# A change to a kernel

A Trainium2 kernel in Tile. Each change is traced through the code before it is run; then its result is given, and at the end why.

## The inputs

From the reference program:

~~~python
D_MODEL = 1024
BATCH = 1
SEQ = 1024
DEPTH = 2
CTX_LEN = 256
GRID_W = 64
N_MIXERS = 2
N_ATTN_LAYERS = (DEPTH + 1) // 2
N_SSD_LAYERS = DEPTH // 2
EPS = 1e-6
ATTN_HEAD_DIM = 64
ATTN_HEADS = D_MODEL // ATTN_HEAD_DIM
ATTN_KV_HEADS = 4
ATTN_GROUP = ATTN_HEADS // ATTN_KV_HEADS
ATTN_WIDTH = ATTN_HEADS * ATTN_HEAD_DIM
ATTN_KV_WIDTH = ATTN_KV_HEADS * ATTN_HEAD_DIM
ATTN_IN = 2 * ATTN_WIDTH + 2 * ATTN_KV_WIDTH
WINDOW = 128
BLOCK = 128
ROPE_BASE = 10000.0
SSD_WIDTH = 2 * D_MODEL
SSD_HEAD_DIM = 64
SSD_HEADS = SSD_WIDTH // SSD_HEAD_DIM
SSD_GROUPS = 8
SSD_HEADS_PER_GROUP = SSD_HEADS // SSD_GROUPS
SSD_STATE = 128
SSD_CONV = 5
SSD_CHUNK = 128
SSD_CONV_DIM = SSD_WIDTH + 2 * SSD_GROUPS * SSD_STATE
SSD_IN = SSD_WIDTH + SSD_CONV_DIM + 2 * SSD_HEADS
kernel_name = "hybrid_swa_ssd_diffusion_prefix"
_drawn_inputs = setup_inputs
def setup_inputs(seed: int = 0) -> dict:
    key = jax.random.key(seed)
    ks = jax.random.split(key, 20)
    f32 = jnp.float32
    nrm = lambda k, shape, s: jax.random.normal(k, shape, f32) * s
    dt0 = jnp.exp(jax.random.uniform(ks[12], (N_SSD_LAYERS, 2, SSD_HEADS), f32,
                                     math.log(1e-3), math.log(1e-1)))
    return {
        'x': nrm(ks[0], (BATCH, SEQ, D_MODEL), 1.0),
        'c': nrm(ks[1], (BATCH, D_MODEL), 1.0),
        'ctx': nrm(ks[2], (BATCH, CTX_LEN, D_MODEL), 1.0),
        'c_ctx': nrm(ks[3], (D_MODEL,), 1.0),
        'w_ada': nrm(ks[4], (DEPTH, D_MODEL, 3 * D_MODEL), 0.5 * D_MODEL ** -0.5),
        'b_ada': nrm(ks[5], (DEPTH, 3 * D_MODEL), 0.02),
        'attn_w_in': nrm(ks[6], (N_ATTN_LAYERS, D_MODEL, ATTN_IN), D_MODEL ** -0.5),
        'attn_sink': nrm(ks[7], (N_ATTN_LAYERS, ATTN_HEADS), 0.5),
        'attn_w_out': nrm(ks[8], (N_ATTN_LAYERS, ATTN_WIDTH, D_MODEL), ATTN_WIDTH ** -0.5),
        'ssd_w_in': nrm(ks[9], (N_SSD_LAYERS, D_MODEL, SSD_IN), D_MODEL ** -0.5),
        'ssd_conv_w': nrm(ks[10], (N_SSD_LAYERS, SSD_CONV, SSD_CONV_DIM), SSD_CONV ** -0.5),
        'ssd_conv_b': nrm(ks[11], (N_SSD_LAYERS, SSD_CONV_DIM), 0.02),
        'ssd_dt_bias': dt0 + jnp.log(-jnp.expm1(-dt0)),
        'ssd_a_log': jnp.log(jax.random.uniform(ks[13], (N_SSD_LAYERS, 2, SSD_HEADS), f32, 1.0, 16.0)),
        'ssd_d': 1.0 + nrm(ks[14], (N_SSD_LAYERS, SSD_HEADS), 0.1),
        'ssd_norm_w': 1.0 + nrm(ks[15], (N_SSD_LAYERS, SSD_WIDTH), 0.1),
        'ssd_w_out': nrm(ks[16], (N_SSD_LAYERS, SSD_WIDTH, D_MODEL), SSD_WIDTH ** -0.5),
        'final_norm_w': 1.0 + nrm(ks[17], (D_MODEL,), 0.1),
    }
def setup_inputs(seed=0):
    import zlib
    import numpy as np
    out = dict(_drawn_inputs(seed))
    spreads = {}
    factors = {'ctx': 3.868, 'attn_sink': 8.0, 'ssd_conv_b': 6.717, 'ssd_d': 4.949}
    for name, (base, spread) in spreads.items():
        noise = np.random.default_rng([zlib.crc32(name.encode()), seed]).standard_normal(out[name].shape)
        drawn = base * np.exp(spread * noise) if base else spread * noise
        out[name] = __import__('jax').numpy.asarray(drawn.astype(out[name].dtype))
    for name, factor in factors.items():
        out[name] = (out[name] * factor).astype(out[name].dtype)
    return out
~~~

## The kernel

This version passes the check below. Parts that the changes do not touch are left out, as marked.

~~~python
from contextlib import ExitStack
import concourse.bass as bass
import concourse.tile as tile
from concourse import mybir
from concourse._compat import with_exitstack
from concourse.masks import make_identity
F32 = mybir.dt.float32
BF16 = mybir.dt.bfloat16
F32R = mybir.dt.float32r
AF = mybir.ActivationFunctionType
ALU = mybir.AluOpType
PSUM = bass.MemoryType.PSUM
DRAM = bass.MemoryType.DRAM
P = 128
D = 1024
KT = D // P
LAT = 1024
CTX = 256
EPS = 1e-6
NEG = -1.0e30
BIG = 1.0e30
TT = [(0, 512), (512, 512), (1024, 256)]
HEADS = 16
KV = 4
HD = 64
SCALE = HD ** -0.5
G = 8
R = 4
HP = 64
NST = 128
NCH = LAT // P
NCC = CTX // P
SW = 2048
BUFS = dict(
    wr=2, wh=2, wl=2, arow=1, sqt=2, ut=3, ar=2, ah=2, al=2,
    pj=1, S=2, pt=2, pv=1,
    rope_b=2, qf=3, qh=3, ql=2, kHH=2, kLL=2, qs=2, sgt=2, sm=7, mx=2, nm=2, es=2, sums=2, ph=2, pl=2, co=1, ot=2,
    oraw=3, h1=2, wada=2, sqa=1,
    craw=3, cacc512=4, cacc256=1, bT512=2, bT256=1, cT512=3, cth2=2, xn3=3, xn2=1, bn3=3, bn2=1, sz=8, xw=2, hf=2, hb=8, bc=2, M=2, y2=1, y=2, xs=1, uT=2,
    ss=2, sk=2, dg=2, st=2, po=1, pcb=1,
)
NORM_POOL = 2
AHEAD = 1
PLP = ()
PACE = 2
_STOP = None
class Kernel:
    def __init__(self, ctx, tc, a, dump=None):
        self.ctx, self.tc, self.nc, self.a = ctx, tc, tc.nc, a
        self.dump = dump or {}
        self.n = 0
    def pool(self, name, bufs=1, space=None, ctx=None, side=None):
        kw = {} if side is None else {"side": side}
        if space is not None:
            kw["space"] = space
        if space != DRAM:
            kw["reuse_waits"] = "tile"
        return (ctx or self.ctx).enter_context(self.tc.tile_pool(name=name, bufs=bufs, **kw))
    def t(self, pool, shape, dt, tag, bufs=None):
        self.n += 1
        kw = {"bufs": bufs or BUFS.get(tag, 1)}
        return pool.tile(shape, dt, tag=tag, name=f"{tag}_{self.n}", **kw)
    def build(self):
# ... lines 64 to 76 left out
        self.h_d = [[t(self.dr, [P, n], F32, f"h{k}_{i}") for i, (_, n) in enumerate(TT)] for k in range(KT)]
        with ExitStack() as c1:
            self.load_cond(self.pool("cond", ctx=c1))
        self.layer0()
        if _STOP == "attn":
            return
        with ExitStack() as c1:
            self.psA = self.pool("psB", space=PSUM, ctx=c1)
            self.layer1(c1)
    def load_cond(self, p):
        nc, t, cp = self.nc, self.t, self.cp
        cc = t(p, [P, KT, 2], F32, "cc")
        nc.sync.dma_start(cc, self.a["cc"].rearrange("p (k c) -> p k c", k=KT))
        th = t(p, [P, KT, 2], F32, "cth")
        nc.scalar.activation(th, cc, AF.Tanh, scale=0.5)
        nc.vector.tensor_scalar_mul(cc, cc, 0.5)
        cs = t(p, [P, KT, 2], F32, "cs")
        nc.vector.scalar_tensor_tensor(cs, in0=th, scalar=1.0, in1=cc, op0=ALU.add, op1=ALU.mult)
        self.cs = t(cp, [P, KT, 4], F32R, "csr")
        nc.vector.tensor_copy(self.cs[:, :, 0:2], cs)
        nc.vector.tensor_sub(self.cs[:, :, 2:4], cs, self.cs[:, :, 0:2])
        self.bada = t(cp, [P, 2, 24], F32, "bada")
        nc.sync.dma_start(self.bada, self.a["bada"].rearrange("p (l t) -> p l t", l=2))
    def adaln_col(self, layer, n, pool, ps, g=1, raw=None):
        nc, t = self.nc, self.t
        st = {}
        def step(q):
            if q == 0:
                st["ps"] = t(ps, [P, 1024], F32, "S")[:, :512]
            if raw is None:
                w = t(pool, [P, g, 512], F32, "ar")
                nc.sync.dma_start(w, self.a["w_ada"][layer, n, q * g : (q + 1) * g].rearrange("k p c -> p k c"))
            else:
                w = raw[:, q * g : (q + 1) * g]
            h = t(pool, [P, g, 512], F32R, "ah")
            l = t(pool, [P, g, 512], F32R, "al")
            nc.scalar.copy(h, w)
            nc.vector.tensor_sub(l, w, h)
            for x in range(g):
                k = q * g + x
                nc.tensor.matmul(st["ps"][:4], self.cs[:, k, :], h[:, x], start=k == 0, stop=False)
                nc.tensor.matmul(st["ps"][:4], self.cs[:, k, :], l[:, x], start=False, stop=k == KT - 1)
        def fin():
            row = t(pool, [P, 512], F32, "arow")[:4]
            nc.scalar.copy(row, st["ps"][:4])
            mt = t(ps, [P, 512], F32, "pt")
            for j in range(4):
                nc.tensor.transpose(mt[:, 4 * j : 4 * j + 4], row[:, j * P : (j + 1) * P], self.ident[:4, :4])
            m = self.mod[layer][:, n * 4 : n * 4 + 4, :]
            mv = mt[:, :16].rearrange("p (a b) -> p a b", b=4)
            nc.vector.tensor_tensor(m, mv[:, :, 0:2], self.bada[:, layer, n * 4 : n * 4 + 4].unsqueeze(2).broadcast_to([P, 4, 2]), op=ALU.add)
            nc.vector.tensor_tensor(m, mv[:, :, 2:4], m, op=ALU.add)
            if n // 2 == 1:
                nc.vector.tensor_scalar_add(m, m, 1.0)
            if n // 2 == 2 and layer == 0:
                nc.vector.tensor_scalar_mul(m, m, 0.5)
        return [lambda q=q: step(q) for q in range(KT // g)] + [fin]
    def split_w(self, raw, shape, eng=None):
        nc = self.nc
        h = self.t(self.wp, shape, F32R, "wh")
        nc.scalar.copy(h, raw)
        l = self.t(self.wp, shape, F32R, "wl")
        (eng or nc.vector).tensor_tensor(l, raw, h, op=ALU.subtract)
        return h, l
    def load_w(self, src, kt=KT, cols=P, eng=None):
        raw = self.t(self.wp, [P, kt, cols], F32, "wr")
        self.nc.sync.dma_start(raw, src.rearrange("p (k c) -> p k c", k=kt))
        return self.split_w(raw, [P, kt, cols], eng)
    def mm3(self, ps, pairs):
        n = len(pairs)
        for i, (lh, ll, rh, rl) in enumerate(pairs):
            self.nc.tensor.matmul(ps, lh, rh, start=i == 0, stop=False)
            self.nc.tensor.matmul(ps, lh, rl, start=False, stop=False)
            self.nc.tensor.matmul(ps, ll, rh, start=False, stop=i == n - 1)
    def proj(self, pspool, w, i, tag="pj", m=P):
        return self.proj_h(pspool, [w], self.uH, self.uL, i, tag, m)
    def load_halves(self, src, eng=None):
        return [self.load_w(src[:, e * 512 : (e + 1) * 512], 4, eng=eng) for e in range(2)]
    def proj_h(self, pspool, ws, rH, rL, i, tag="pj", m=P):
        n = TT[i][1]
        e = KT // len(ws)
        ps = self.t(pspool, [P, 1024 if tag == "S" else 512], F32, tag)
        self.mm3(ps[:m, :n], [(ws[k // e][0][:, k % e, :m], ws[k // e][1][:, k % e, :m], rH[i][:, k, :], rL[i][:, k, :]) for k in range(KT)])
        return ps
    def rstd(self, pool, pspool, sq, n, width):
        nc = self.nc
        ps = self.t(pspool, [P, 512], F32, "pj")
# ... lines 164 to 179 left out
    def alloc_u(self):
        self.uH = [self.t(self.up, [P, KT, n], F32R, f"uH{i}") for i, (_, n) in enumerate(TT)]
        self.uL = [self.t(self.up, [P, KT, n], F32R, f"uL{i}") for i, (_, n) in enumerate(TT)]
    def modulate(self, layer, pool, h, i, n, k):
        nc = self.nc
        c = 0 if i < 2 else 1
        m = self.mod[layer]
        sc, sh = m[:, 8 + k, c : c + 1], m[:, k, c : c + 1]
        uh = self.uH[i][:, k, :]
        nc.scalar.activation(uh, h, AF.Identity, scale=sc, bias=sh)
        nc.vector.tensor_scalar(out=h, in0=h, scalar1=sc, scalar2=sh, op0=ALU.mult, op1=ALU.add)
        eng = nc.gpsimd if k % 4 == 3 else nc.vector
        eng.tensor_tensor(self.uL[i][:, k, :], h, uh, op=ALU.subtract)
    def xin(self, i):
        s, n = TT[i]
        return self.a["xT"][:, s : s + n] if i < 2 else self.a["ctxT"]
    def layer0(self):
        nc, t, a = self.nc, self.t, self.a
        cps = ExitStack()
        BUFS.update(S=1, pj=4)
        self.psA = self.pool("psA", space=PSUM, ctx=cps)
        NB = (LAT + CTX) // P
        self.alloc_u()
        cw = ExitStack()
        self.wp = self.pool("wq", ctx=cw)
        with ExitStack() as c1:
            self.norm0(c1)
        ckv = ExitStack()
        kvp = self.pool("kv", ctx=ckv, side="right")
        self.v = t(kvp, [P, NB, KV, 2 * HD], F32R, "v")
        self.kHH = [t(kvp, [P, LAT + CTX], F32R, f"kHH{j}") for j in range(KV)]
        self.kL = [t(kvp, [P, LAT + CTX], F32R, f"kL{x}") for x in range(KV // 2)]
        self.sel = t(kvp, [R, 2, P], F32, "sel")
        nc.sync.dma_start(self.sel, a["sel"])
        self.mask = t(kvp, [P, 1152], BF16, "mask")
        self.nsink = t(kvp, [P, HEADS], F32, "nsink")
        self.sink = t(kvp, [P, HEADS], F32, "sink")
        with ExitStack() as c1:
            p = self.pool("qp", ctx=c1)
            self.qkvg(p)
        if "u" in self.dump:
            for i, (s, n) in enumerate(TT):
                self.dump_split("u", self.uH[i], self.uL[i], i, n, s)
        cw.close()
        cps.close()
        with ExitStack() as c1:
            BUFS.update(S=2, pj=1)
            self.psA = self.pool("psT", space=PSUM, ctx=c1)
            self.attention(c1)
            BUFS.update(pj=2)
        ckv.close()
    def norm0(self, c0):
        nc, t = self.nc, self.t
        ps = self.psA
        p1 = self.pool("n0", ctx=c0, side="right")
        hs, raws = {}, {}
        def load_x(i):
            n = TT[i][1]
            hs[i] = t(p1, [P, KT, n], F32, f"hin{i}")
            src = self.xin(i).rearrange("(k p) n -> p k n", p=P)
            for e in range(2):
                nc.sync.dma_start(hs[i][:, 4 * e : 4 * e + 4], src[:, 4 * e : 4 * e + 4])
        def load_ada(n):
            raws[n] = t(p1, [P, KT, 512], F32, "wada")
            for e in range(2):
                nc.sync.dma_start(raws[n][:, 4 * e : 4 * e + 4], self.a["w_ada"][0, n, 4 * e : 4 * e + 4].rearrange("k p c -> p k c"))
        def stats(i):
            n = TT[i][1]
            pn = t(ps, [P, 512], F32, "pj")
            for k in range(KT):
                sq = t(p1, [P, n], F32, "sqt")
                nc.scalar.activation(sq, hs[i][:, k], AF.Square)
                nc.tensor.matmul(pn[:, :n], self.ones, sq, start=k == 0, stop=k == KT - 1)
            r = t(p1, [P, n], F32, "sqa")
            nc.scalar.activation(r, pn[:, :n], AF.Sqrt, bias=self.eps, scale=1.0 / D)
            nc.vector.reciprocal(r, r)
            for k in range(KT):
                nc.vector.tensor_mul(hs[i][:, k], hs[i][:, k], r)
        load_x(0)
        for n in (0, 2, 1, 3):
            load_ada(n)
        load_x(1)
        load_x(2)
        stats(0)
        for n in (0, 2, 1, 3):
            for f in self.adaln_col(0, n, p1, ps, 2, raws[n]):
                f()
        for i in range(3):
            if i:
                stats(i)
            for k in range(KT):
                self.modulate(0, p1, hs[i][:, k], i, TT[i][1], k)
    def rope(self, pool, ps, i, out):
        nc = self.nc
        s, n = TT[i]
        b = self.t(pool, [P, 512], F32, "rope_b")
        s -= self.rope_o
        nc.vector.tensor_mul(out, ps, self.cos[:, s : s + n])
        nc.vector.stream_shuffle(b, ps, mask=[(j + 16) % 32 for j in range(32)])
        nc.gpsimd.tensor_tensor(b, b, self.sin[:, s : s + n], op=ALU.mult)
        nc.vector.tensor_add(out, out, b)
    def load_rope(self, p, s, n):
        self.rope_o = s
        self.cos = self.t(p, [P, n], F32, "cos")
        self.sin = self.t(p, [P, n], F32, "sin")
        self.nc.sync.dma_start(self.cos, self.a["cos"][:, s : s + n])
        self.nc.sync.dma_start(self.sin, self.a["sin"][:, s : s + n])
# ... lines 287 to 300 left out
    def q_step(self, p, w, x, i):
        nc = self.nc
        h, l = self.qk(p, self.proj_h(self.psA, w, self.uH, self.uL, i), i)
        z = (x // 2) % 2
        for e in range(2):
            nc.sync.dma_start(self.q_d[x // 2][i][2 * (x % 2) + e, z], h[e * HD : (e + 1) * HD, :].bitcast(F32))
            nc.sync.dma_start(self.q_d[x // 2][i][2 * (x % 2) + e, 1 - z], l[e * HD : (e + 1) * HD, :].bitcast(F32))
# ... lines 308 to 310 left out
        pj = self.proj_h(self.psA, w, self.uH, self.uL, i)
# ... lines 312 to 315 left out
    def qkvg(self, p):
        nc, t, a = self.nc, self.t, self.a
        ps = self.psA
# ... lines 319 to 323 left out
        NB = (LAT + CTX) // P
# ... lines 325 to 328 left out
        for layer, n in [(0, 4), (0, 5)] + [(1, n) for n in range(6)]:
            ada += self.adaln_col(layer, n, p, ps)
        def fill(m):
            for f in ada[:m]:
                f()
            del ada[:m]
# ... lines 335 to 365 left out
    def att_front(self, p, x, i, j, b):
        nc, t = self.nc, self.t
        ps = self.psA
# ... lines 369 to 380 left out
        W = len(kb) * P
# ... lines 382 to 384 left out
        for r in range(R):
            S = t(ps, [P, 1024], F32, "S")
# ... lines 387 to 405 left out
        ps = self.psA
# ... lines 407 to 433 left out
        oh = oH[i][:, 2 * j : 2 * j + 2, o : o + P]
        nc.scalar.copy(oh, ot)
        nc.gpsimd.tensor_tensor(oL[i][:, 2 * j : 2 * j + 2, o : o + P], ot, oh, op=ALU.subtract)
    def attention(self, c0):
        nc, t, a = self.nc, self.t, self.a
        ps = self.psA
        p = self.pool("att", ctx=c0)
        BUFS.update(wr=2, wh=3, wl=3)
# ... lines 442 to 447 left out
        def q1(x):
            self.q_step(pq, self.load_halves(a["wq"][x], nc.gpsimd), x, 1)
        def g1(x):
            self.g_step(pq, self.load_halves(a["wg"][x], nc.gpsimd), x, 1)
        def out_steps(i):
            s, n = TT[i]
            c = 0 if i < 2 else 1
            st = {}
            def one(m):
                p = self.po
                w = self.load_halves(a["wo"][m], nc.gpsimd)
                h1 = t(p, [P, n], F32, "h1")
                nc.sync.dma_start(h1, self.xin(i)[m * P : (m + 1) * P, :])
                pj = self.proj_h(ps, w, oH, oL, i, "S" if i == 1 and m % 3 else "pj")
                nc.vector.scalar_tensor_tensor(h1, in0=pj[:, :n], scalar=self.mod[0][:, 16 + m, c : c + 1], in1=h1, op0=ALU.mult, op1=ALU.add)
                nc.sync.dma_start(self.h_d[m][i], h1)
                if m == 0:
                    st["acc"] = t(p, [P, n], F32, "sqa")
                    nc.scalar.activation(st["acc"], h1, AF.Square)
                else:
                    sq = t(p, [P, n], F32, "ut")
                    nc.scalar.activation(sq, h1, AF.Square)
                    nc.gpsimd.tensor_tensor(st["acc"], st["acc"], sq, op=ALU.add)
            def fin():
                p = self.po
                r = self.rstd(p, ps, st["acc"], n, D)
                self.uH[i] = t(self.up, [P, KT, n], F32R, f"uH{i}")
                self.uL[i] = t(self.up, [P, KT, n], F32R, f"uL{i}")
                for k in range(KT):
                    h = t(p, [P, n], F32, "h1")
                    nc.sync.dma_start(h, self.h_d[k][i])
                    nc.vector.tensor_mul(h, h, r)
                    self.modulate(1, p, h, i, n, k)
            return [lambda m=m: one(m) for m in range(KT)] + [fin]
        pr = [lambda x=x: q1(x) for x in range(8)] + [lambda x=x: g1(x) for x in range(8)]
        fill = {2: pr[:5], 0: pr[5:], 1: out_steps(2) + out_steps(0)}
# ... lines 484 to 503 left out
                with self.tc.high_priority(offset=-300), self.tc.issue_after(self.last[max(-len(self.last), -PACE)]):
                    fl[done[i]]()
                done[i] += 1
        for f in out_steps(1):
            f()
        BUFS.update(wr=2, wh=2, wl=2)
        if "u1" in self.dump:
            for i, (s, n) in enumerate(TT):
                self.dump_split("u1", self.uH[i], self.uL[i], i, n, s)
    def layer1(self, c0):
        with ExitStack() as c1:
            self.ssd(c1)
        with ExitStack() as c1:
            self.wp = self.pool("wso", ctx=c1)
            self.ssd_out1(self.pool("out1", ctx=c1))
    def ssd_consts(self, p, c0):
        nc, t, a = self.nc, self.t, self.a
        ps = self.psA
        T = LAT + CTX
        NT = NCH + NCC
        dr = self.dr
        self.cw = t(p, [P, 32, 5], F32, "cw")
# ... lines 526 to 541 left out
        self.eal = t(p, [P, 64, NT], F32, "eal")
        self.acs_d = t(dr, [64, LAT], F32, "acs")
        eal_d = t(dr, [1, 64, NT], F32, "eald")
        with ExitStack() as c1:
            q = self.pool("dtp", ctx=c1)
            wr = t(q, [P, KT, 64], F32, "wdt")
            nc.sync.dma_start(wr, a["w_dt"].rearrange("p (k c) -> p k c", k=KT))
            wh = t(q, [P, KT, 64], F32R, "wdth")
            nc.scalar.copy(wh, wr)
            wl = t(q, [P, KT, 64], F32R, "wdtl")
            nc.vector.tensor_sub(wl, wr, wh)
            db = t(q, [64, 1], F32, "db")
            nc.sync.dma_start(db, a["dt_bias"])
            al = t(q, [64, 1], F32, "al")
            nc.sync.dma_start(al, a["a_log"])
            nc.scalar.activation(al, al, AF.Exp)
            nc.vector.tensor_scalar_mul(al, al, -1.0)
            dt = t(q, [64, T], F32, "dt")
            for i, (s, n) in enumerate(TT):
                pj = self.proj(ps, (wh, wl), i, m=64)
                nc.scalar.activation(dt[:, s : s + n], pj[:64, :n], AF.Identity, bias=db)
            w1 = t(q, [64, T], F32, "w1")
            w2 = t(q, [64, T], F32, "w2")
            w3 = t(q, [64, T], F32, "w3")
            nc.vector.scalar_tensor_tensor(w1, in0=dt, scalar=-1.0, in1=dt, op0=ALU.mult, op1=ALU.min)
            nc.scalar.activation(w1, w1, AF.Exp)
            nc.vector.tensor_scalar_add(w2, w1, 1.0)
# ... lines 569 to 572 left out
            nc.vector.tensor_mul(w1, w1, w3)
            nc.vector.tensor_add(w1, w1, w2)
            nc.vector.scalar_tensor_tensor(dt, in0=dt, scalar=0.0, in1=w1, op0=ALU.max, op1=ALU.add)
            ln = t(q, [64, T], F32, "ln")
            nc.vector.tensor_scalar_max(ln, dt, 1.0e-38)
            nc.scalar.activation(ln, ln, AF.Ln)
            da = w1
            nc.vector.tensor_scalar(out=da, in0=dt, scalar1=al, scalar2=None, op0=ALU.mult)
            keep = w2
            nc.vector.memset(keep, 1.0)
            kv = keep.rearrange("p (c n) -> p c n", n=P)
            nc.vector.memset(kv[:32, :, 0:1], 0.0)
            nc.vector.memset(kv[32:, :, P - 1 : P], 0.0)
            acs = w3
            nc.vector.tensor_tensor_scan(out=acs[:32], data0=keep[:32], data1=da[:32], initial=0.0, op0=ALU.mult, op1=ALU.add)
            nc.vector.tensor_tensor_scan(out=acs[32:, ::-1], data0=keep[32:, ::-1], data1=da[32:, ::-1], initial=0.0, op0=ALU.mult, op1=ALU.add)
            nc.sync.dma_start(self.acs_d, acs[:, :LAT])
            av = acs.rearrange("p (c n) -> p c n", n=P)
            tot = t(q, [64, NT], F32, "tot")
            nc.vector.tensor_copy(tot[:32], av[:32, :, P - 1])
            nc.vector.tensor_copy(tot[32:], av[32:, :, 0])
            et = t(q, [64, NT], F32, "et")
            nc.scalar.activation(et, tot, AF.Exp)
            nc.sync.dma_start(eal_d[0], et)
            nc.sync.dma_start(self.eal, eal_d.broadcast_to([P, 64, NT]))
            nc.vector.tensor_sub(ln, ln, acs)
            dd = w1
            nc.vector.tensor_sub(dd.rearrange("p (c n) -> p c n", n=P), tot.unsqueeze(2).broadcast_to([64, NT, P]), av)
            nc.scalar.activation(dd, dd, AF.Exp)
            nc.vector.tensor_mul(dd, dd, dt)
            nc.scalar.activation(acs, acs, AF.Exp)
            for c in range(NT):
                sl = slice(c * P, (c + 1) * P)
                pt = t(ps, [P, 512], F32, "pt")
                nc.tensor.transpose(pt[:, 0:64], dd[:, sl], self.ident[:64, :64])
                nc.scalar.copy(self.dtdec[:, c, :], pt[:, 0:64])
# ... lines 609 to 613 left out
                    nc.scalar.copy(self.vf[:, c, :], pt[:, 128:160])
                    nc.vector.tensor_sub(self.dl[:, c, :], pt[:, 160:192], self.vf[:, c, :])
                    nc.scalar.copy(self.dtb[:, c, :], pt[:, 224:256])
    def conv(self, p, ps, x, tts, pout, tag, use=None):
        nc, t = self.nc, self.t
        w = self.load_w(self.a["w_x"][x])
        raws, outs = {}, {}
        def taps(i):
            n = TT[i][1]
            raw = raws[i]
            acc = t(pout, [P, n], F32, f"{tag}{n}")
            nc.scalar.activation(acc, raw[:, 2 : 2 + n], AF.Identity, scale=self.cw[:, x, 2:3], bias=self.cb[:, x : x + 1])
            for j in (0, 1, 3, 4):
                nc.vector.scalar_tensor_tensor(acc, in0=raw[:, j : j + n], scalar=self.cw[:, x, j : j + 1], in1=acc, op0=ALU.mult, op1=ALU.add)
            th = t(p, [P, 512], F32, "cth2")[:, :n]
            nc.scalar.activation(th, acc, AF.Tanh)
            nc.vector.scalar_tensor_tensor(acc, in0=th, scalar=1.0, in1=acc, op0=ALU.add, op1=ALU.mult)
            outs[i] = acc
            if use is not None:
                use(i, acc)
        for i in tts:
            n = TT[i][1]
            raw = raws[i] = t(p, [P, 516], F32, "craw")
            pj = self.proj(ps, w, i)
            nc.scalar.copy(raw[:, 2 : 2 + n], pj[:, :n])
            if i != 1:
                nc.gpsimd.memset(raw[:, 0:2], 0.0)
            else:
                nc.gpsimd.tensor_copy(raw[:, 0:2], raws[0][:, 512:514])
                nc.gpsimd.tensor_copy(raws[0][:, 514:516], raw[:, 2:4])
            if i != 0:
                nc.gpsimd.memset(raw[:, 2 + n : 4 + n], 0.0)
                if i == 1:
                    taps(0)
                taps(i)
        return outs
    def ssd(self, c0):
        nc, t, a = self.nc, self.t, self.a
        ps = self.psA
        self.uN_d = [t(self.dr, [2, P, P * NCH], F32, f"uN{g}") for g in range(G)]
        self.wp = self.pool("ws", ctx=c0)
        self.ssd_consts(self.pool("ssdc", ctx=c0), c0)
        cf = ExitStack()
        pf = self.pool("front", ctx=cf, side="right")
        p = self.pool("scan", ctx=c0)
        GR = [(0, 4), (4, 4), (8, 2)]
        def toknat(dst, o):
            def use(i, acc):
                m = GR[i][1]
                pt = t(ps, [P, 512], F32, "pt")
                for x in range(m):
                    nc.tensor.transpose(pt[:, x * P : (x + 1) * P], acc[:, x * P : (x + 1) * P], self.ident)
                nc.scalar.copy(dst[i][:, :, o : o + P], pt[:, : m * P].rearrange("p (c n) -> p c n", n=P))
            return use
        def front(g):
            tts = (2, 0, 1) if g == 0 else (0, 1, 2)
            xn = [t(p, [P, m, R * HP], F32, f"xn{min(m, 3)}") for _, m in GR]
# ... lines 671 to 687 left out
        def scan(g, xn, bn, bT, cT, szs):
            X = lambda c: xn[c // 4][:, c % 4, :]
            B = lambda c: bn[c // 4][:, c % 4, :]
            def hd(d):
                return slice(32 * d + 4 * g, 32 * d + 4 * g + 4)
            def state(c, d):
                xw = t(p, [P, R, HP], F32, "xw")
                nc.gpsimd.tensor_tensor(xw, X(c).rearrange("p (r h) -> p r h", r=R),
                                        self.dtdec[:, c, hd(d)].unsqueeze(2).broadcast_to([P, R, HP]), op=ALU.mult)
                st = t(ps, [P, 256], F32, "st")
                nc.tensor.matmul(st, B(c), xw.rearrange("p r h -> p (r h)"), start=True, stop=True)
                return st
            def step(h, c, d, tag):
                st = state(c, d)
                hn = t(p, [P, R, HP], F32, tag)
                nc.gpsimd.tensor_tensor(hn, h, self.eal[:, hd(d), c].unsqueeze(2).broadcast_to([P, R, HP]), op=ALU.mult)
                nc.vector.tensor_add(hn, hn, st.rearrange("p (r h) -> p r h", r=R))
                return hn
            hs = []
            for d in range(2):
                first, second = (8, 9) if d == 0 else (9, 8)
                st = state(first, d)
                h = t(p, [P, R, HP], F32, "hf")
                nc.scalar.copy(h, st.rearrange("p (r h) -> p r h", r=R))
                hs.append(step(h, second, d, "hf" if d == 0 else "hb"))
            hb = {NCH - 1: hs[1]}
# ... lines 714 to 716 left out
            for c in range(NCH):
                cs = slice(c * P, (c + 1) * P)
                ch = slice(c % 4 * P, (c % 4 + 1) * P)
                bc = t(p, [P, 2, R, P], F32, "bc")
                for d in range(2):
                    nc.sync.dma_start(bc[:, d], self.acs_d[hd(d), cs].unsqueeze(0).broadcast_to([P, R, P]))
                nc.gpsimd.affine_select(out=bc[:, 0], in_=bc[:, 0], pattern=[[0, R], [1, P]], compare_op=ALU.is_ge, fill=BIG, base=0, channel_multiplier=-1)
                nc.gpsimd.affine_select(out=bc[:, 1], in_=bc[:, 1], pattern=[[0, R], [-1, P]], compare_op=ALU.is_gt, fill=BIG, base=0, channel_multiplier=1)
                M = t(p, [P, R, P], F32, "M")
                for r in range(R):
                    hr = 4 * g + r
                    nc.vector.scalar_tensor_tensor(M[:, r], in0=bc[:, 1, r], scalar=self.dl[:, c, hr : hr + 1], in1=bc[:, 0, r], op0=ALU.add, op1=ALU.min)
                    nc.scalar.activation(M[:, r], M[:, r], AF.Exp, bias=self.vf[:, c, hr : hr + 1])
                pcb = t(ps, [P, P], F32, "pcb")
                nc.tensor.matmul(pcb, bT[c // 4][:, ch], cT[c // 4][:, ch], start=True, stop=True)
                nc.vector.tensor_tensor(M, M, pcb.unsqueeze(1).broadcast_to([P, R, P]), op=ALU.mult)
                xs = t(p, [P, R, HP], F32, "xs")
                dg = t(p, [P, 1], F32, "dg")
                nc.vector.tensor_tensor_reduce(out=xs.rearrange("p r h -> p (r h)")[:, :P], in0=pcb, in1=self.ident, scale=1.0, scalar=0.0, op0=ALU.mult, op1=ALU.add, accum_out=dg)
                sk = t(p, [P, R], F32, "sk")
                nc.vector.scalar_tensor_tensor(sk, in0=self.dtb[:, c, 4 * g : 4 * g + 4], scalar=dg, in1=self.dsk[:, 4 * g : 4 * g + 4], op0=ALU.mult, op1=ALU.add)
                po = t(ps, [P, 512], F32, "po")
                nc.tensor.matmul(po[:, :256], cT[c // 4][:, ch], hf.rearrange("p r h -> p (r h)"), start=True, stop=True)
# ... lines 740 to 742 left out
                    nc.tensor.matmul(yd[:, r * HP : (r + 1) * HP], M[:, r], X(c)[:, r * HP : (r + 1) * HP], start=True, stop=True)
                if c < NCH - 1:
                    hf = step(hf, c, 0, "hf")
                y2 = t(p, [P, 2, R, HP], F32, "y2")
                nc.vector.tensor_tensor(y2, po.rearrange("p (d r h) -> p d r h", d=2, r=R),
                                        self.eacs[:, c, :].rearrange("p (d q) -> p d q", d=2)[:, :, 4 * g : 4 * g + 4].unsqueeze(3).broadcast_to([P, 2, R, HP]), op=ALU.mult)
                y = t(p, [P, R, HP], F32, "y")
                nc.gpsimd.tensor_tensor(xs, X(c).rearrange("p (r h) -> p r h", r=R), sk.unsqueeze(2).broadcast_to([P, R, HP]), op=ALU.mult)
                nc.gpsimd.tensor_tensor(y, y2[:, 0], y2[:, 1], op=ALU.add)
                nc.gpsimd.tensor_tensor(y, y, xs, op=ALU.add)
                nc.vector.tensor_add(y, y, yd.rearrange("p (r h) -> p r h", r=R))
                yf = y.rearrange("p r h -> p (r h)")
                nc.vector.tensor_mul(yf, yf, szs[c])
                ss = t(p, [P, 1], F32, "ss")
                nc.scalar.activation(y2[:, 0].rearrange("p r h -> p (r h)"), yf, AF.Square, scale=1.0 / 16.0, accum_out=ss)
                nc.gpsimd.tensor_scalar(out=ss, in0=ss, scalar1=4.0 * EPS, scalar2=None, op0=ALU.add)
                nc.gpsimd.tensor_tensor(ss, ss, self.half, op=ALU.pow)
                nc.vector.tensor_scalar_mul(yf, yf, ss)
                pt = t(ps, [P, 512], F32, "pt")
                uT = t(p, [P, 2, P], F32, "uT")
                for e in range(2):
                    nc.tensor.transpose(pt[:, e * P : (e + 1) * P], yf[:, e * P : (e + 1) * P], self.ident)
                    nc.scalar.activation(uT[:, e], pt[:, e * P : (e + 1) * P], AF.Copy, scale=self.nw[:, 2 * g + e : 2 * g + e + 1])
# ... lines 766 to 772 left out
        self.ssd_out0(po)
    def out_tail(self, p, i, h2, fw, st):
        nc, t, a = self.nc, self.t, self.a
        pn = t(self.psA, [P, 512], F32, "pj")
        nc.tensor.matmul(pn, self.ones, st, start=True, stop=True)
        r = t(p, [P, 512], F32, "sqa")
        nc.scalar.activation(r, pn, AF.Sqrt, bias=self.eps, scale=1.0 / D)
# ... lines 780 to 791 left out
    def out_split(self, p, uH, uL, k, i):
        nc = self.nc
        o = self.t(p, [P, 512], F32, "oraw")
        nc.sync.dma_start(o, self.uN_d[k // 2][k % 2, :, 512 * i : 512 * i + 512])
        nc.scalar.copy(uH[k // 8][:, k % 8, :], o)
        nc.vector.tensor_sub(uL[k // 8][:, k % 8, :], o, uH[k // 8][:, k % 8, :])
    def ssd_out0(self, p):
        nc, t, a = self.nc, self.t, self.a
        ps = self.psA
# ... lines 801 to 803 left out
        uL = [t(self.up, [P, KT, 512], F32R, f"uL{e}") for e in range(2)]
# ... lines 805 to 827 left out
    def ssd_out1(self, p):
        nc, t, a = self.nc, self.t, self.a
        ps = self.psA
        uH = [t(p, [P, KT, 512], F32R, f"oH{e}") for e in range(2)]
        uL = [t(p, [P, KT, 512], F32R, f"oL{e}") for e in range(2)]
        for k in range(16):
            self.out_split(p, uH, uL, k, 1)
        acc = t(p, [P, 512], F32, "sqa")
        h2 = []
        for m in range(KT):
            w = [self.load_w(a["w_so"][m, e]) for e in range(2)]
            h = t(p, [P, 512], F32, "h2", bufs=KT)
            nc.sync.dma_start(h, self.h_d[m][1])
            pj = t(ps, [P, 512], F32, "pj")
            self.mm3(pj, [(w[k // 8][0][:, k % 8, :], w[k // 8][1][:, k % 8, :], uH[k // 8][:, k % 8, :], uL[k // 8][:, k % 8, :]) for k in range(16)])
            nc.vector.scalar_tensor_tensor(h, in0=pj, scalar=self.mod[1][:, 16 + m, 0:1], in1=h, op0=ALU.mult, op1=ALU.add)
            self.out_stats(p, h, m, acc)
            h2.append(h)
        self.out_tail(p, 1, h2, self.fw, acc)
# ... lines 847 to 855 left out
def body(ctx, tc, a, dump=None):
    k = Kernel(ctx, tc, a, dump)
    k.build()
# ... lines 859 to 875 left out
    def tiles(w, cols=P):
        k, n = w.shape
        return np.ascontiguousarray(w.reshape(k // P, P, n // cols, cols).transpose(2, 1, 0, 3)).reshape(n // cols, P, -1)
# ... lines 879 to 891 left out
    d["wo"] = tiles(i["attn_w_out"][0][perm])
# ... lines 893 to 908 left out
    d["w_dt"] = tiles(w[:, SW + 4096 :], 64)[0]
# ... lines 910 to 918 left out
def kernel(**inputs):
# ... lines 920 to 924 left out
    a = {n: nc.dram_tensor(n, x.shape, mybir.dt.from_np(x.dtype), kind="ExternalInput").ap() for n, x in arrays.items()}
    a["out"] = nc.dram_tensor("out", (D, LAT), F32, kind="ExternalOutput").ap()
# ... lines 927 to 930 left out
OPTS=dict(schedule_with_timeline_sim=True)
~~~

## The check

Each version is built for the chip and then run in the instruction-level simulator with its race detector on. The run must end, and the outputs must be finite and agree with the reference within bounds. A version can fail by a data race, a semaphore race, a deadlock, NaN or inf, wrong values, a read of memory that it has not written, or a refusal by the build. The simulator fills memory that was never written with NaN and refuses most reads of bytes that still belong to an earlier tile. Tile gives a tile its slot at its first write; tiles of one tag take their slots in the order in which the code first writes them, while other ready work may be reordered; a deadlock over slots is found when the kernel is built.

## Change 1, to the kernel above

~~~diff
--- before.py
+++ after.py
@@ -180,16 +180,15 @@
     def alloc_u(self):
         self.uH = [self.t(self.up, [P, KT, n], F32R, f"uH{i}") for i, (_, n) in enumerate(TT)]
         self.uL = [self.t(self.up, [P, KT, n], F32R, f"uL{i}") for i, (_, n) in enumerate(TT)]
-    def modulate(self, layer, pool, h, i, n, k):
+    def modulate(self, layer, h, r, i, k):
         nc = self.nc
         c = 0 if i < 2 else 1
         m = self.mod[layer]
         sc, sh = m[:, 8 + k, c : c + 1], m[:, k, c : c + 1]
         uh = self.uH[i][:, k, :]
-        nc.scalar.activation(uh, h, AF.Identity, scale=sc, bias=sh)
-        nc.vector.tensor_scalar(out=h, in0=h, scalar1=sc, scalar2=sh, op0=ALU.mult, op1=ALU.add)
-        eng = nc.gpsimd if k % 4 == 3 else nc.vector
-        eng.tensor_tensor(self.uL[i][:, k, :], h, uh, op=ALU.subtract)
+        nc.vector.scalar_tensor_tensor(h, in0=h, scalar=sc, in1=r, op0=ALU.mult, op1=ALU.mult)
+        nc.scalar.activation(uh, h, AF.Identity, bias=sh)
+        nc.vector.scalar_tensor_tensor(self.uL[i][:, k, :], in0=h, scalar=sh, in1=uh, op0=ALU.add, op1=ALU.subtract)
     def xin(self, i):
         s, n = TT[i]
         return self.a["xT"][:, s : s + n] if i < 2 else self.a["ctxT"]
@@ -225,9 +224,8 @@
         with ExitStack() as c1:
             BUFS.update(S=2, pj=1)
             self.psA = self.pool("psT", space=PSUM, ctx=c1)
-            self.attention(c1)
+            self.attention(c1, ckv)
             BUFS.update(pj=2)
-        ckv.close()
     def norm0(self, c0):
         nc, t = self.nc, self.t
         ps = self.psA
@@ -253,22 +251,21 @@
             r = t(p1, [P, n], F32, "sqa")
             nc.scalar.activation(r, pn[:, :n], AF.Sqrt, bias=self.eps, scale=1.0 / D)
             nc.vector.reciprocal(r, r)
-            for k in range(KT):
-                nc.vector.tensor_mul(hs[i][:, k], hs[i][:, k], r)
+            return r
         load_x(0)
         for n in (0, 2, 1, 3):
             load_ada(n)
         load_x(1)
         load_x(2)
-        stats(0)
+        r = stats(0)
         for n in (0, 2, 1, 3):
             for f in self.adaln_col(0, n, p1, ps, 2, raws[n]):
                 f()
         for i in range(3):
             if i:
-                stats(i)
+                r = stats(i)
             for k in range(KT):
-                self.modulate(0, p1, hs[i][:, k], i, TT[i][1], k)
+                self.modulate(0, hs[i][:, k], r, i, k)
     def rope(self, pool, ps, i, out):
         nc = self.nc
         s, n = TT[i]
@@ -434,7 +431,7 @@
         oh = oH[i][:, 2 * j : 2 * j + 2, o : o + P]
         nc.scalar.copy(oh, ot)
         nc.gpsimd.tensor_tensor(oL[i][:, 2 * j : 2 * j + 2, o : o + P], ot, oh, op=ALU.subtract)
-    def attention(self, c0):
+    def attention(self, c0, ckv):
         nc, t, a = self.nc, self.t, self.a
         ps = self.psA
         p = self.pool("att", ctx=c0)
@@ -456,7 +453,9 @@
             def one(m):
                 p = self.po
                 w = self.load_halves(a["wo"][m], nc.gpsimd)
-                h1 = t(p, [P, n], F32, "h1")
+                h1 = t(self.o1, [P, n], F32, "h1k") if i == 1 else t(p, [P, n], F32, "h1")
+                if i == 1:
+                    st[m] = h1
                 nc.sync.dma_start(h1, self.xin(i)[m * P : (m + 1) * P, :])
                 pj = self.proj_h(ps, w, oH, oL, i, "S" if i == 1 and m % 3 else "pj")
                 nc.vector.scalar_tensor_tensor(h1, in0=pj[:, :n], scalar=self.mod[0][:, 16 + m, c : c + 1], in1=h1, op0=ALU.mult, op1=ALU.add)
@@ -474,10 +473,12 @@
                 self.uH[i] = t(self.up, [P, KT, n], F32R, f"uH{i}")
                 self.uL[i] = t(self.up, [P, KT, n], F32R, f"uL{i}")
                 for k in range(KT):
-                    h = t(p, [P, n], F32, "h1")
-                    nc.sync.dma_start(h, self.h_d[k][i])
-                    nc.vector.tensor_mul(h, h, r)
-                    self.modulate(1, p, h, i, n, k)
+                    if i == 1:
+                        h = st[k]
+                    else:
+                        h = t(p, [P, n], F32, "h1")
+                        nc.sync.dma_start(h, self.h_d[k][i])
+                    self.modulate(1, h, r, i, k)
             return [lambda m=m: one(m) for m in range(KT)] + [fin]
         pr = [lambda x=x: q1(x) for x in range(8)] + [lambda x=x: g1(x) for x in range(8)]
         fill = {2: pr[:5], 0: pr[5:], 1: out_steps(2) + out_steps(0)}
@@ -504,8 +505,15 @@
                 with self.tc.high_priority(offset=-300), self.tc.issue_after(self.last[max(-len(self.last), -PACE)]):
                     fl[done[i]]()
                 done[i] += 1
-        for f in out_steps(1):
-            f()
+        ckv.close()
+        self.cf = ExitStack()
+        self.pf = self.pool("front", ctx=self.cf, side="right")
+        self.cdt = ExitStack()
+        self.pdt = self.pool("dtp", ctx=self.cdt, side="right")
+        with ExitStack() as c1:
+            self.o1 = self.pool("o1", ctx=c1, side="right")
+            for f in out_steps(1):
+                f()
         BUFS.update(wr=2, wh=2, wl=2)
         if "u1" in self.dump:
             for i, (s, n) in enumerate(TT):
@@ -516,10 +524,9 @@
         with ExitStack() as c1:
             self.wp = self.pool("wso", ctx=c1)
             self.ssd_out1(self.pool("out1", ctx=c1))
-    def ssd_consts(self, p, c0):
+    def ssd_consts(self, p):
         nc, t, a = self.nc, self.t, self.a
         ps = self.psA
-        T = LAT + CTX
         NT = NCH + NCC
         dr = self.dr
         self.cw = t(p, [P, 32, 5], F32, "cw")
@@ -542,27 +549,31 @@
         self.eal = t(p, [P, 64, NT], F32, "eal")
         self.acs_d = t(dr, [64, LAT], F32, "acs")
         eal_d = t(dr, [1, 64, NT], F32, "eald")
-        with ExitStack() as c1:
-            q = self.pool("dtp", ctx=c1)
-            wr = t(q, [P, KT, 64], F32, "wdt")
-            nc.sync.dma_start(wr, a["w_dt"].rearrange("p (k c) -> p k c", k=KT))
-            wh = t(q, [P, KT, 64], F32R, "wdth")
-            nc.scalar.copy(wh, wr)
-            wl = t(q, [P, KT, 64], F32R, "wdtl")
-            nc.vector.tensor_sub(wl, wr, wh)
-            db = t(q, [64, 1], F32, "db")
-            nc.sync.dma_start(db, a["dt_bias"])
-            al = t(q, [64, 1], F32, "al")
-            nc.sync.dma_start(al, a["a_log"])
-            nc.scalar.activation(al, al, AF.Exp)
-            nc.vector.tensor_scalar_mul(al, al, -1.0)
-            dt = t(q, [64, T], F32, "dt")
-            for i, (s, n) in enumerate(TT):
-                pj = self.proj(ps, (wh, wl), i, m=64)
-                nc.scalar.activation(dt[:, s : s + n], pj[:64, :n], AF.Identity, bias=db)
-            w1 = t(q, [64, T], F32, "w1")
-            w2 = t(q, [64, T], F32, "w2")
-            w3 = t(q, [64, T], F32, "w3")
+        q = self.pdt
+        wr = t(q, [P, KT, 64], F32, "wdt")
+        nc.sync.dma_start(wr, a["w_dt"].rearrange("p (k c) -> p k c", k=KT))
+        wh = t(q, [P, KT, 64], F32R, "wdth")
+        nc.scalar.copy(wh, wr)
+        wl = t(q, [P, KT, 64], F32R, "wdtl")
+        nc.vector.tensor_sub(wl, wr, wh)
+        db = t(q, [64, 1], F32, "db")
+        nc.sync.dma_start(db, a["dt_bias"])
+        al = t(q, [64, 1], F32, "al")
+        nc.sync.dma_start(al, a["a_log"])
+        nc.scalar.activation(al, al, AF.Exp)
+        nc.vector.tensor_scalar_mul(al, al, -1.0)
+        keep = t(q, [64, 4, P], F32, "keep")
+        nc.vector.memset(keep, 1.0)
+        nc.vector.memset(keep[:32, :, 0:1], 0.0)
+        nc.vector.memset(keep[32:, :, P - 1 : P], 0.0)
+        keep = keep.rearrange("p c n -> p (c n)")
+        for i in (2, 0, 1):
+            s, n = TT[i]
+            nb = n // P
+            c0 = s // P
+            pj = self.proj(ps, (wh, wl), i, m=64)
+            dt, w1, w2, w3, ln = [t(q, [64, 512], F32, x)[:, :n] for x in ("dt", "w1", "w2", "w3", "ln")]
+            nc.scalar.activation(dt, pj[:64, :n], AF.Identity, bias=db)
             nc.vector.scalar_tensor_tensor(w1, in0=dt, scalar=-1.0, in1=dt, op0=ALU.mult, op1=ALU.min)
             nc.scalar.activation(w1, w1, AF.Exp)
             nc.vector.tensor_scalar_add(w2, w1, 1.0)
@@ -573,36 +584,31 @@
             nc.vector.tensor_mul(w1, w1, w3)
             nc.vector.tensor_add(w1, w1, w2)
             nc.vector.scalar_tensor_tensor(dt, in0=dt, scalar=0.0, in1=w1, op0=ALU.max, op1=ALU.add)
-            ln = t(q, [64, T], F32, "ln")
             nc.vector.tensor_scalar_max(ln, dt, 1.0e-38)
             nc.scalar.activation(ln, ln, AF.Ln)
             da = w1
             nc.vector.tensor_scalar(out=da, in0=dt, scalar1=al, scalar2=None, op0=ALU.mult)
-            keep = w2
-            nc.vector.memset(keep, 1.0)
-            kv = keep.rearrange("p (c n) -> p c n", n=P)
-            nc.vector.memset(kv[:32, :, 0:1], 0.0)
-            nc.vector.memset(kv[32:, :, P - 1 : P], 0.0)
             acs = w3
-            nc.vector.tensor_tensor_scan(out=acs[:32], data0=keep[:32], data1=da[:32], initial=0.0, op0=ALU.mult, op1=ALU.add)
-            nc.vector.tensor_tensor_scan(out=acs[32:, ::-1], data0=keep[32:, ::-1], data1=da[32:, ::-1], initial=0.0, op0=ALU.mult, op1=ALU.add)
-            nc.sync.dma_start(self.acs_d, acs[:, :LAT])
+            nc.vector.tensor_tensor_scan(out=acs[:32], data0=keep[:32, :n], data1=da[:32], initial=0.0, op0=ALU.mult, op1=ALU.add)
+            nc.vector.tensor_tensor_scan(out=acs[32:, ::-1], data0=keep[32:, :n][:, ::-1], data1=da[32:, ::-1], initial=0.0, op0=ALU.mult, op1=ALU.add)
+            if i < 2:
+                nc.sync.dma_start(self.acs_d[:, s : s + n], acs)
             av = acs.rearrange("p (c n) -> p c n", n=P)
-            tot = t(q, [64, NT], F32, "tot")
+            tot = t(q, [64, 4], F32, "tot")[:, :nb]
             nc.vector.tensor_copy(tot[:32], av[:32, :, P - 1])
             nc.vector.tensor_copy(tot[32:], av[32:, :, 0])
-            et = t(q, [64, NT], F32, "et")
+            et = t(q, [64, 4], F32, "et")[:, :nb]
             nc.scalar.activation(et, tot, AF.Exp)
-            nc.sync.dma_start(eal_d[0], et)
-            nc.sync.dma_start(self.eal, eal_d.broadcast_to([P, 64, NT]))
+            nc.sync.dma_start(eal_d[0][:, c0 : c0 + nb], et)
             nc.vector.tensor_sub(ln, ln, acs)
             dd = w1
-            nc.vector.tensor_sub(dd.rearrange("p (c n) -> p c n", n=P), tot.unsqueeze(2).broadcast_to([64, NT, P]), av)
+            nc.vector.tensor_sub(dd.rearrange("p (c n) -> p c n", n=P), tot.unsqueeze(2).broadcast_to([64, nb, P]), av)
             nc.scalar.activation(dd, dd, AF.Exp)
             nc.vector.tensor_mul(dd, dd, dt)
             nc.scalar.activation(acs, acs, AF.Exp)
-            for c in range(NT):
-                sl = slice(c * P, (c + 1) * P)
+            for b in range(nb):
+                c = c0 + b
+                sl = slice(b * P, (b + 1) * P)
                 pt = t(ps, [P, 512], F32, "pt")
                 nc.tensor.transpose(pt[:, 0:64], dd[:, sl], self.ident[:64, :64])
                 nc.scalar.copy(self.dtdec[:, c, :], pt[:, 0:64])
@@ -614,6 +620,7 @@
                     nc.scalar.copy(self.vf[:, c, :], pt[:, 128:160])
                     nc.vector.tensor_sub(self.dl[:, c, :], pt[:, 160:192], self.vf[:, c, :])
                     nc.scalar.copy(self.dtb[:, c, :], pt[:, 224:256])
+        nc.sync.dma_start(self.eal, eal_d.broadcast_to([P, 64, NT]))
     def conv(self, p, ps, x, tts, pout, tag, use=None):
         nc, t = self.nc, self.t
         w = self.load_w(self.a["w_x"][x])
@@ -652,10 +659,11 @@
         ps = self.psA
         self.uN_d = [t(self.dr, [2, P, P * NCH], F32, f"uN{g}") for g in range(G)]
         self.wp = self.pool("ws", ctx=c0)
-        self.ssd_consts(self.pool("ssdc", ctx=c0), c0)
-        cf = ExitStack()
-        pf = self.pool("front", ctx=cf, side="right")
-        p = self.pool("scan", ctx=c0)
+        self.ssd_consts(self.pool("ssdc", ctx=c0))
+        self.cdt.close()
+        cf, pf = self.cf, self.pf
+        ps2 = self.pool("scan", ctx=c0)
+        p = self.pool("sfront", ctx=c0)
         GR = [(0, 4), (4, 4), (8, 2)]
         def toknat(dst, o):
             def use(i, acc):
@@ -691,7 +699,7 @@
             def hd(d):
                 return slice(32 * d + 4 * g, 32 * d + 4 * g + 4)
             def state(c, d):
-                xw = t(p, [P, R, HP], F32, "xw")
+                xw = t(ps2, [P, R, HP], F32, "xw")
                 nc.gpsimd.tensor_tensor(xw, X(c).rearrange("p (r h) -> p r h", r=R),
                                         self.dtdec[:, c, hd(d)].unsqueeze(2).broadcast_to([P, R, HP]), op=ALU.mult)
                 st = t(ps, [P, 256], F32, "st")
@@ -699,7 +707,7 @@
                 return st
             def step(h, c, d, tag):
                 st = state(c, d)
-                hn = t(p, [P, R, HP], F32, tag)
+                hn = t(ps2, [P, R, HP], F32, tag)
                 nc.gpsimd.tensor_tensor(hn, h, self.eal[:, hd(d), c].unsqueeze(2).broadcast_to([P, R, HP]), op=ALU.mult)
                 nc.vector.tensor_add(hn, hn, st.rearrange("p (r h) -> p r h", r=R))
                 return hn
@@ -707,7 +715,7 @@
             for d in range(2):
                 first, second = (8, 9) if d == 0 else (9, 8)
                 st = state(first, d)
-                h = t(p, [P, R, HP], F32, "hf")
+                h = t(ps2, [P, R, HP], F32, "hf")
                 nc.scalar.copy(h, st.rearrange("p (r h) -> p r h", r=R))
                 hs.append(step(h, second, d, "hf" if d == 0 else "hb"))
             hb = {NCH - 1: hs[1]}
@@ -717,12 +725,12 @@
             for c in range(NCH):
                 cs = slice(c * P, (c + 1) * P)
                 ch = slice(c % 4 * P, (c % 4 + 1) * P)
-                bc = t(p, [P, 2, R, P], F32, "bc")
+                bc = t(ps2, [P, 2, R, P], F32, "bc")
                 for d in range(2):
                     nc.sync.dma_start(bc[:, d], self.acs_d[hd(d), cs].unsqueeze(0).broadcast_to([P, R, P]))
                 nc.gpsimd.affine_select(out=bc[:, 0], in_=bc[:, 0], pattern=[[0, R], [1, P]], compare_op=ALU.is_ge, fill=BIG, base=0, channel_multiplier=-1)
                 nc.gpsimd.affine_select(out=bc[:, 1], in_=bc[:, 1], pattern=[[0, R], [-1, P]], compare_op=ALU.is_gt, fill=BIG, base=0, channel_multiplier=1)
-                M = t(p, [P, R, P], F32, "M")
+                M = t(ps2, [P, R, P], F32, "M")
                 for r in range(R):
                     hr = 4 * g + r
                     nc.vector.scalar_tensor_tensor(M[:, r], in0=bc[:, 1, r], scalar=self.dl[:, c, hr : hr + 1], in1=bc[:, 0, r], op0=ALU.add, op1=ALU.min)
@@ -730,10 +738,10 @@
                 pcb = t(ps, [P, P], F32, "pcb")
                 nc.tensor.matmul(pcb, bT[c // 4][:, ch], cT[c // 4][:, ch], start=True, stop=True)
                 nc.vector.tensor_tensor(M, M, pcb.unsqueeze(1).broadcast_to([P, R, P]), op=ALU.mult)
-                xs = t(p, [P, R, HP], F32, "xs")
-                dg = t(p, [P, 1], F32, "dg")
+                xs = t(ps2, [P, R, HP], F32, "xs")
+                dg = t(ps2, [P, 1], F32, "dg")
                 nc.vector.tensor_tensor_reduce(out=xs.rearrange("p r h -> p (r h)")[:, :P], in0=pcb, in1=self.ident, scale=1.0, scalar=0.0, op0=ALU.mult, op1=ALU.add, accum_out=dg)
-                sk = t(p, [P, R], F32, "sk")
+                sk = t(ps2, [P, R], F32, "sk")
                 nc.vector.scalar_tensor_tensor(sk, in0=self.dtb[:, c, 4 * g : 4 * g + 4], scalar=dg, in1=self.dsk[:, 4 * g : 4 * g + 4], op0=ALU.mult, op1=ALU.add)
                 po = t(ps, [P, 512], F32, "po")
                 nc.tensor.matmul(po[:, :256], cT[c // 4][:, ch], hf.rearrange("p r h -> p (r h)"), start=True, stop=True)
@@ -743,23 +751,23 @@
                     nc.tensor.matmul(yd[:, r * HP : (r + 1) * HP], M[:, r], X(c)[:, r * HP : (r + 1) * HP], start=True, stop=True)
                 if c < NCH - 1:
                     hf = step(hf, c, 0, "hf")
-                y2 = t(p, [P, 2, R, HP], F32, "y2")
+                y2 = t(ps2, [P, 2, R, HP], F32, "y2")
                 nc.vector.tensor_tensor(y2, po.rearrange("p (d r h) -> p d r h", d=2, r=R),
                                         self.eacs[:, c, :].rearrange("p (d q) -> p d q", d=2)[:, :, 4 * g : 4 * g + 4].unsqueeze(3).broadcast_to([P, 2, R, HP]), op=ALU.mult)
-                y = t(p, [P, R, HP], F32, "y")
+                y = t(ps2, [P, R, HP], F32, "y")
                 nc.gpsimd.tensor_tensor(xs, X(c).rearrange("p (r h) -> p r h", r=R), sk.unsqueeze(2).broadcast_to([P, R, HP]), op=ALU.mult)
                 nc.gpsimd.tensor_tensor(y, y2[:, 0], y2[:, 1], op=ALU.add)
                 nc.gpsimd.tensor_tensor(y, y, xs, op=ALU.add)
                 nc.vector.tensor_add(y, y, yd.rearrange("p (r h) -> p r h", r=R))
                 yf = y.rearrange("p r h -> p (r h)")
                 nc.vector.tensor_mul(yf, yf, szs[c])
-                ss = t(p, [P, 1], F32, "ss")
+                ss = t(ps2, [P, 1], F32, "ss")
                 nc.scalar.activation(y2[:, 0].rearrange("p r h -> p (r h)"), yf, AF.Square, scale=1.0 / 16.0, accum_out=ss)
                 nc.gpsimd.tensor_scalar(out=ss, in0=ss, scalar1=4.0 * EPS, scalar2=None, op0=ALU.add)
                 nc.gpsimd.tensor_tensor(ss, ss, self.half, op=ALU.pow)
                 nc.vector.tensor_scalar_mul(yf, yf, ss)
                 pt = t(ps, [P, 512], F32, "pt")
-                uT = t(p, [P, 2, P], F32, "uT")
+                uT = t(ps2, [P, 2, P], F32, "uT")
                 for e in range(2):
                     nc.tensor.transpose(pt[:, e * P : (e + 1) * P], yf[:, e * P : (e + 1) * P], self.ident)
                     nc.scalar.activation(uT[:, e], pt[:, e * P : (e + 1) * P], AF.Copy, scale=self.nw[:, 2 * g + e : 2 * g + e + 1])
~~~

### Trace

1. Hunks in order.
 - `modulate` takes `r` and folds the norm factor in; `h`, `uH`, `uL` are touched.
 - `layer0` passes `ckv` into `attention` and no longer closes it.
 - `norm0`: `stats` returns `r` (tag "sqa") and the multiply loop goes.
 - `one(m)`: for `i == 1`, `h1` comes from `self.o1`, tag "h1k", and is kept in `st[m]`.
 - `fin`: for `i == 1`, `h = st[k]` replaces the reload from `h_d`.
 - End of `attention`: `ckv.close()`, then right-side pools "front", "dtp", "o1".
 - `ssd_consts`: work is done per token tile, in order 2, 0, 1, with [64, 512] tiles from `self.pdt`; `keep` becomes its own tile; `eal_d` is written in column pieces and read at the end.
 - `ssd`: `cdt.close()`, with pools "scan" (`ps2`) and "sfront" (`p`).
 - `scan`: its tiles move to `ps2`.

2. `modulate` arithmetic. The old form was h·r, then `scale=sc, bias=sh`. The new form is `(h*sc)*r`, then `+sh` for `uh`, then `(h + sh) - uh` for `uL`. The value is the same up to rounding, and `uL` still completes `uh`. `sc` and `sh` are [P, 1] columns of `self.mod`, `r` is [P, n], and all operands are in SBUF starting at partition 0. `h` is written in place before both readers, and that dependence is tracked. The new signature `(layer, h, r, i, k)` matches both calls. This is legal and the values hold.

3. Does `r` in `norm0` survive until its last reader? "sqa" has 1 slot. The trips are: `stats(0)` writes r0, `adaln_col` uses tags ar, ah, al and arow, `modulate` k=0..7 reads r0, and then `stats(1)` first writes r1. r0's readers all precede r1 and need nothing later. The same holds for r2. Closed by `r = stats(i)` standing before the k loop of its own trip.

4. Tile "h1k". The helper is `kw = {"bufs": bufs or BUFS.get(tag, 1)}`. The call `t(self.o1, [P, n], F32, "h1k")` gives no `bufs`. The dict `BUFS` has `h1=2` and no "h1k", the pool is opened with default `bufs=1`, and no printed `BUFS.update` names it. The tag therefore has one slot of 512·4 = 2048 bytes per partition. By contrast, `ssd_out1` holds eight tiles and says so: `bufs=KT`.

5. Slot walk for `out_steps(1)`, called as `for f in out_steps(1): f()`.
 - m=0: `nc.sync.dma_start(h1, ...)` is the first write and h1k#0 takes the only slot. `scalar_tensor_tensor`, the store to `h_d[0][1]` and `Square` into `st["acc"]` follow. `st[0]` keeps it.
 - m=1: `nc.sync.dma_start(h1, ...)` first writes h1k#1 and needs that slot, so h1k#0 must be released.
 - Later accessors of h1k#0 are in `fin` at k=0: `h = st[k]`, then `modulate(1, h, r, 1, 0)`, whose three instructions all touch it.

6. Can those accessors run before h1k#1 is written? Their operand `r` is `self.rstd(p, ps, st["acc"], n, D)`. `st["acc"]` is complete only after `nc.gpsimd.tensor_tensor(st["acc"], st["acc"], sq, op=ALU.add)` for m=1..7, and the `sq` of m=1 is `Square` of h1k#1. The chain is: write h1k#1 → Square → acc → `r` → `modulate` on h1k#0 → release of h1k#0 → write h1k#1. It is a cycle. Part of `rstd` is left out, but it receives `st["acc"]` and the result is the norm factor, so the dependence on acc stands.

7. Could a middle or last trip escape, or could the release come before `fin`? At m=4 and m=7 the same slot would be wanted while an earlier tile is held by `st`. A release depends on all accessors of a tile, and the `fin` reads are accessors. Reordering by priority cannot help, since every edge is data or slot. Nor is the slot reused silently without a wait. The cycle holds on every schedule.

8. Right-side pools. The order is kv closed, front, dtp and o1 opened, o1 closed by its `with`, dtp closed by `self.cdt.close()` in `ssd`, and front kept as `cf`. The visible opens and closes nest last in, first out. Attention's last uses of v and kHH come before `out_steps(1)`, which reads `oH`, `oL`, weights and `xin`. Part of `attention` is left out, so where its other pools sit is not judged. Total space cannot be formed.

9. `ssd_consts` tiles. dt, w1, w2, w3 and ln each have 1 slot, and none is kept past its trip. Trip i=2: s=1024, n=256, nb=2, c0=8, so c runs 8, 9 and `sl` 0:128, 128:256. Trip i=0: c0=0, c 0..3. Trip i=1: c0=4, c 4..7. All ten columns of `eal_d` are written (8:10, 0:4, 4:8) before the closing `nc.sync.dma_start(self.eal, ...)`, and a tracked DRAM tile orders that read. `acs_d` gets 0:512 and 512:1024, all of LAT.

10. Is it sound to restart each scan with `initial=0.0`? `keep` is zero at column 0 of every 128 for rows 0..31 and at column 127 for rows 32..63, so each chunk restarts anyway. `keep[:32, :n]` with n=256 covers two full chunks. `keep` was set by three memsets covering all 4·128 columns. `acs` is w3, stored to `acs_d` before `Exp` overwrites it in place, and that write-after-read is tracked. The removed `T` might be named in left-out lines; no printed line uses it after the change.

11. `ps2` and `p` in `scan`. Tags such as hf and hb are now allocated through `step` in `ps2`. hf still has 2 slots and hb 8, the same counts as before. xs, dg, sk, y2, y, ss and uT keep one name each and are written before they are read. The kept tiles in `hb` stay at 8 slots. Nothing new is held here.

12. Weighing. One fault is certain: a single "h1k" slot against eight tiles all held until `fin`. It needs no particular timing and closes a slot cycle that is found while the kernel is built. The scan restart, the `eal_d` pieces and the `modulate` algebra all closed. The forecast is a deadlock over slots at the m=1 load of `out_steps(1)`.

Verdict before the run: it deadlocks (chance of passing: 4 in 100).

### Result

The version deadlocked.

~~~text
DeadlockException: Deadlock detected!
Tile uH2_4295_19596 (needed by I-19597, InstDMACopy from kernel.py::821) is waiting for a slot of tag 'uH2' of pool 'u' (bufs=1); all of that tag's slots are held by uH2_1759_7118.
Tile h1k_2140_8562 (needed by I-8563, InstDMACopy from kernel.py::459) is waiting for a slot of tag 'h1k' of pool 'o1' (bufs=1); all of that tag's slots are held by h1k_2131_8519.
Tile uL2_4324_19825 (needed by I-19826, InstDMACopy from kernel.py::821) is waiting for a slot of tag 'uL2' of pool 'u' (bufs=1); all of that tag's slots are held by uL2_1760_7119.
Tile wr_2333_9710 (needed by I-9711, InstDMACopy from kernel.py::143) is waiting for a slot of tag 'wr' of pool 'ws' (bufs=2); all of that tag's slots are held by wr_2304_9492, wr_2322_9628.
Tile wh_2305_9494 (needed by I-9495, InstTensorCopy from kernel.py::137) is waiting for a slot of tag 'wh' of pool 'ws' (bufs=2); all of that tag's slots are held by wh_2269_9222, wh_2287_9358.
Tile S_2168_8696 (needed by I-8697, InstMatmult from kernel.py::148) is waiting for a slot of tag 'S' of pool 'psT' (bufs=2); all of that tag's slots are held by S_2141_8564, S_2150_8608.
Tile wr_2182_8776 (needed by I-8777, InstDMACopy from kernel.py::143) is waiting for a slot of tag 'wr' of pool 'wo' (bufs=2); all of that tag's slots are held by wr_2173_8732, wr_2179_8770.
Tile wh_2174_8734 (needed by I-8735, InstTensorCopy from kernel.py::137) is waiting for a slot of tag 'wh' of pool 'wo' (bufs=3); all of that tag's slots are held by wh_2162_8684, wh_2165_8690, wh_2171_8728.
If the tiles on a line above must be live at the same time, raise bufs= for their tag or give some of them another tag.
  line 935, in kernel: with tile.TileContext(nc, schedule_with_timeline_sim=True) as tc:
~~~

## Trying a fix

Steps 4 to 6 of the trace found it: in the message, `h1k_2140_8562` waits for the one slot of tag 'h1k' in pool 'o1' (bufs=1), which `h1k_2131_8519` holds until `fin`. Eight tiles are kept in `st`, so the call needs `bufs=KT`, as `h2` has.

~~~diff
--- before.py
+++ after.py
@@ -454,5 +454,5 @@
                 p = self.po
                 w = self.load_halves(a["wo"][m], nc.gpsimd)
-                h1 = t(self.o1, [P, n], F32, "h1k") if i == 1 else t(p, [P, n], F32, "h1")
+                h1 = t(self.o1, [P, n], F32, "h1k", bufs=KT) if i == 1 else t(p, [P, n], F32, "h1")
                 if i == 1:
                     st[m] = h1
~~~

With eight slots, each of the eight loads gets its own, so no load waits for `fin` and the cycle is gone. Pool 'o1' grows from 2048 to 16384 bytes per partition beside front, dtp and the attention pools; that total cannot be formed from the printed lines. The other waiting tiles are in the same or later stages and likely follow from the stop. Space is the main risk. Chance of passing: 86 in 100.

The patched version passed the check.

The run confirms that eight slots let the build order every load and that pool 'o1' at 16384 bytes per partition fits; the patched version was not run on a chip. The patch cures the fault for the check, with no added wait. It gives up 14336 bytes per partition against one slot and no part of the change. An `h1k` entry of 8 in `BUFS` would serve as well.

## Why change 1 failed

The rule that decides the case comes from the code and the message: tiles of one tag that are alive together need one slot each, and a tag named neither in `BUFS` nor with a `bufs` argument gets one. Before the change, tag "h1" managed with two slots because `fin` reloaded each tile from `self.h_d[k][i]`, so no tile outlived its step.

On a chip. The build stops while the instructions are being ordered, so no program exists and nothing reaches a chip.

The trace in hindsight. One detail of step 3 is wrong: `norm0` calls `adaln_col` with `raws[n]`, so `raw` is not None and tag "ar" is not used there. The conclusion about `r` does not rest on it. Steps 4 to 7 decided the case and hold. Step 6 took the result of `rstd`, partly left out, to depend on `st["acc"]`; the message fits. Step 8 left the pool layout and the total space open. The patched version keeps the same pool order and passes, which settles both for the check.

To carry over. When a change keeps tiles of a loop for a later pass instead of reloading them, look up the slot count of their tag, including the default for a new tag name. Compare it with the number of tiles alive when the later pass first reads.
